# A change to a kernel

A Trainium2 kernel in raw Bass. Each change is traced through the code before it is run; then its result is given, and at the end why.

## The inputs

From the reference program:

~~~python
D_MODEL = 1024
BATCH = 1
SEQ = 512
DEPTH = 1
HEAD_DIM = 64
ROPE_THETA = 10000.0
RMS_EPS = 1e-6
NEG_BIG = -1e30
SWA_HEADS = 8
SWA_KV_HEADS = 2
SWA_WINDOW = 128
SWA_BLOCK = 128
NSA_HEADS = 8
NSA_KV_HEADS = 2
CMP_LEN = 32
CMP_STRIDE = 16
CMP_HIDDEN = 256
SEL_BLOCK = 64
SEL_TOPN = 16
SEL_QCHUNK = 64
NSA_WINDOW = 512
NSA_BLOCK = 128
NSA_N_GATES = 3
KV_W = HEAD_DIM * SWA_KV_HEADS
NKV_W = HEAD_DIM * NSA_KV_HEADS
SPLIT_SIZES = (
    SWA_HEADS * HEAD_DIM, KV_W, KV_W,
    NSA_HEADS * HEAD_DIM,
    NKV_W, NKV_W, NKV_W, NKV_W, NKV_W, NKV_W,
    NSA_HEADS * NSA_N_GATES,
)
IN_WIDTH = sum(SPLIT_SIZES)
MIX_WIDTH = (SWA_HEADS + NSA_HEADS) * HEAD_DIM
PEER_HEADS = 8
N_KEYS = 128
N_EXPERTS = N_KEYS * N_KEYS
PEER_QDIM = 256
PEER_TOPK = 16
PEER_CHUNK = 128
kernel_name = "hymba_swa_sink_nsa_peer_block"
_drawn_inputs = setup_inputs
def setup_inputs(seed: int = 0) -> dict:
    key = jax.random.key(seed)
    ks = jax.random.split(key, 20)
    f32 = jnp.float32
    nrm = lambda k, shape, scale: jax.random.normal(k, shape, f32) * scale
    L = DEPTH
    return {
        "x": nrm(ks[0], (BATCH, SEQ, D_MODEL), 1.0),
        "positions": jnp.broadcast_to(jnp.arange(SEQ, dtype=jnp.int32)[None, :], (BATCH, SEQ)),
        "norm_attn": 1.0 + nrm(ks[1], (L, D_MODEL), 0.02),
        "w_in": nrm(ks[2], (L, D_MODEL, IN_WIDTH), D_MODEL ** -0.5),
        "attn_sinks": nrm(ks[3], (L, SWA_HEADS), 0.5),
        "cmp_k_pos": nrm(ks[4], (L, CMP_LEN, HEAD_DIM), 0.1),
        "cmp_k_w1": nrm(ks[5], (L, CMP_LEN * HEAD_DIM, CMP_HIDDEN), (CMP_LEN * HEAD_DIM) ** -0.5),
        "cmp_k_w2": nrm(ks[6], (L, CMP_HIDDEN, HEAD_DIM), CMP_HIDDEN ** -0.5),
        "cmp_v_pos": nrm(ks[7], (L, CMP_LEN, HEAD_DIM), 0.1),
        "cmp_v_w1": nrm(ks[8], (L, CMP_LEN * HEAD_DIM, CMP_HIDDEN), (CMP_LEN * HEAD_DIM) ** -0.5),
        "cmp_v_w2": nrm(ks[9], (L, CMP_HIDDEN, HEAD_DIM), CMP_HIDDEN ** -0.5),
        "w_out": nrm(ks[10], (L, MIX_WIDTH, D_MODEL), MIX_WIDTH ** -0.5),
        "norm_ffn": 1.0 + nrm(ks[11], (L, D_MODEL), 0.02),
        "peer_w_query": nrm(ks[12], (L, D_MODEL, PEER_HEADS * PEER_QDIM), D_MODEL ** -0.5),
        "peer_sub_keys_1": nrm(ks[13], (L, N_KEYS, PEER_QDIM // 2), (PEER_QDIM // 2) ** -0.5),
        "peer_sub_keys_2": nrm(ks[14], (L, N_KEYS, PEER_QDIM // 2), (PEER_QDIM // 2) ** -0.5),
        "peer_expert_down": nrm(ks[15], (L, N_EXPERTS, D_MODEL), D_MODEL ** -0.5),
        "peer_expert_up": nrm(ks[16], (L, N_EXPERTS, D_MODEL), 0.5),
        "norm_f": 1.0 + nrm(ks[17], (D_MODEL,), 0.02),
    }
def setup_inputs(seed=0):
    import zlib
    import numpy as np
    out = dict(_drawn_inputs(seed))
    spreads = {}
    factors = {'norm_attn': 2.812,
     'attn_sinks': 18.427,
     'cmp_k_pos': 4.063,
     'norm_f': 8.254,
     'cmp_v_pos': 3.284,
     'norm_ffn': 3.609}
    for name, (base, spread) in spreads.items():
        noise = np.random.default_rng([zlib.crc32(name.encode()), seed]).standard_normal(out[name].shape)
        drawn = base * np.exp(spread * noise) if base else spread * noise
        out[name] = __import__('jax').numpy.asarray(drawn.astype(out[name].dtype))
    for name, factor in factors.items():
        out[name] = (out[name] * factor).astype(out[name].dtype)
    return out
~~~

## The kernel

This version passes the check below. Parts that the changes do not touch are left out, as marked.

~~~python
import concourse.bass as bass
from concourse import mybir
from concourse.alu_op_type import AluOpType as ALU
import numpy as np
F32, F32R, BF16 = mybir.dt.float32, mybir.dt.float32r, mybir.dt.bfloat16
U32, I32 = mybir.dt.uint32, mybir.dt.int32
ACT = mybir.ActivationFunctionType
X_AXIS = mybir.AxisListType.X
P = 128
T, D = 512, 1024
KC, TB = D // P, T // P
DH, HALF = 64, 32
HEADS, GROUPS = 8, 2
HPG = HEADS // GROUPS
COLS = 512
N_GATES = 3 * HEADS
CMP_LEN, CMP_STRIDE, CMP_HIDDEN = 32, 16, 256
NC = (T - CMP_LEN) // CMP_STRIDE + 1
LP = CMP_LEN // 2
CP = NC + 1
PH, NK, TOPK = 8, 128, 16
NEG = -1e30
EPS = 1e-6
TILES_IN, TILES_OUT, TILES_Q = 4, 2, 4
TILES = TILES_IN + TILES_OUT + TILES_Q
GC = 8
NG = NK // GC
GB = 4
NGB = NK // GB
TG = 32
NTG = T // TG
PSTEP = 4
DR = 4
E_REST = 2 * PH
E_SLOTS = E_REST + 6
E_GATES = E_REST + 10
E_LAST = E_GATES + NTG
NE = E_LAST + 6
POOL_KEYS = {4: 0, 6: 1, 9: 2, 11: 3, 13: 4, 15: 5, 18: 6, 20: 7}
NSUB = NE // GB
G0 = NE // GC
TWO_PI = 2.0 * np.pi
PI_A = 6.28125
PI_B = float(np.float32(np.round((TWO_PI - PI_A) * 2.0 ** 19) / 2.0 ** 19))
PI_C = float(np.float32(TWO_PI - PI_A - PI_B))
ROUND = 1.5 * 2.0 ** 23
PI_CLAMP = float(np.nextafter(np.float32(np.pi), np.float32(0)))
SWA, SEL, WIN = range(3)
UNITS = [(qb, br, h) for qb in range(TB) for br in (SWA, SEL, WIN) for h in range(HEADS)]
K_OF = {SWA: 0, SEL: 2, WIN: 3}
STEP_QB = 3 * HEADS
def width(qb, br):
    return min(qb + 1, 2) * P if br == SWA else (qb + 1) * P
def tile_used(i):
    if i < TILES_IN:
        return "pj_done", TB * (i + 1)
    if i < TILES_IN + TILES_OUT:
        return "wo_ps", TB * (i - TILES_IN + 1)
    return "q_ps", 4 * (i - TILES_IN - TILES_OUT + 1)
def banks_before(g):
    return (g - G0) * 8 + NSUB * 8
def f32(ap):
    return ap.bitcast(F32)
def build(nc, x, pos, params, consts, consts_b, wts, wgate, w1, w2, subkeys, normf, down, up, y):
    at = [16512]
    def size(shape, dt):
        return int(np.prod(shape[1:])) * (2 if dt == BF16 else 4)
    def place(name, shape, dt, offset):
        return nc.alloc_sbuf_tensor_at(name, shape, dt, offset=offset)
    def sb(name, shape, dt=F32):
        t = place(name, shape, dt, at[0])
        at[0] += (size(shape, dt) + 31) // 32 * 32
        return t
# ... lines 74 to 93 left out
    nt = sb("nt", [P, TB])
    base = at[0]
    w_raw = [sb(f"w_raw{i}", [P, KC, COLS]) for i in range(2)]
    w_lo = [place(f"w_lo{i}", [P, KC, COLS], F32R, base + i * 16384) for i in range(2)]
    w_hi = [sb(f"w_hi{i}", [P, KC, COLS], F32R) for i in range(2)]
    q_g1 = place("q_g1", [P, 2, HPG, T], F32, base + 16384)
    after_w = at[0]
    xs = sb("xs", [P, TB, D])
    mixed = xs
# ... lines 103 to 107 left out
    gexp = sb("gexp", [P, TB, N_GATES])
    stage = at[0]
    cos2 = sb("cos2", [P, TB, 2, HALF])
    sin2 = sb("sin2", [P, TB, 2, HALF])
# ... lines 112 to 114 left out
    red2 = sb("red2", [P, TB, HALF])
    scratch = at[0]
    rp_c = [sb(f"rp_c{i}", [P, COLS]) for i in range(2)]
    rp_s = [sb(f"rp_s{i}", [P, COLS]) for i in range(2)]
    roped = [sb(f"roped{i}", [P, COLS]) for i in range(2)]
    wg_at = at[0]
    wg_raw = sb("wg_raw", [P, KC, N_GATES])
    wg_lo = place("wg_lo", [P, KC, N_GATES], F32R, wg_at)
# ... lines 123 to 126 left out
    gexp_T = place("gexp_T", [N_GATES, T], F32, scratch + 10 * 1024)
    end_proj = at[0]
    at[0] = stage
    pr = [sb(f"pr{i}", [P, COLS]) for i in range(3)]
    pt = [sb(f"pt{i}", [P, COLS]) for i in range(3)]
    o_tmp = sb("o_tmp", [P, COLS])
    c_sc = sb("c_sc", [P, TB, HEADS, CP])
    c_pT = sb("c_pT", [P, GROUPS, P])
    assert at[0] <= end_proj
    at[0] = end_proj
    hid_T = [sb(f"hid_T{i}", [GROUPS * NC, CMP_HIDDEN]) for i in range(2)]
    hid = sb("hid", [P, GROUPS * 2, CP])
# ... lines 139 to 148 left out
    c_sum = sb("c_sum", [P, TB, HEADS])
    c_coef = sb("c_coef", [P, TB, HEADS])
    assert at[0] <= 229368, at[0]
    at[0] = after_w
    cand = sb("cand", [P, TB, TOPK, TOPK])
    candw = sb("candw", [P, TB, TOPK * TOPK])
    hit_0 = [sb(f"hit0{s}", [P, TB, TOPK, TOPK]) for s in range(2)]
    assert at[0] == after_w + 16384
    q_sb = [sb(f"q_sb{i}", [P, T]) for i in range(2)]
    sk = sb("sk", [P, 2, NK])
    work = [sb(f"work{i}", [P, TB, NK]) for i in range(2)]
    tv = [[sb(f"tv{r}{s}", [P, TB, TOPK]) for s in range(2)] for r in range(2)]
    ti = [[sb(f"ti{r}{s}", [P, TB, TOPK], U32) for s in range(2)] for r in range(2)]
    tif = [[sb(f"tif{r}{s}", [P, TB, TOPK]) for s in range(2)] for r in range(2)]
    posn = sb("posn", [P, TB, TOPK], U32)
    pab = [[sb(f"pab{r}{s}", [P, TB, TOPK], U32) for s in range(2)] for r in range(2)]
    hit = [hit_0, [sb(f"hit1{s}", [P, TB, TOPK, TOPK]) for s in range(2)]]
    sl_r = [sb(f"sl_r{i}", [P, T]) for i in range(2)]
    score = sb("score", [P, TB, PH, TOPK])
    key = [sb(f"key{s}", [P, TB, PH, TOPK]) for s in range(2)]
    g_sum = sb("g_sum", [P, TB, PH])
    at[0] = slots = max(at[0], base + 11 * NK * TG * 2 + 2 * NGB * TG * GB * 4)
    sl_key = [sb(f"sl_key{s}", [P, T], BF16) for s in range(2)]
    sl_g = [sb(f"sl_g{i}", [P, T], BF16) for i in range(3)]
    assert at[0] <= 229368, at[0]
    tail = (229368 - 7 * 4096) // 32 * 32
    assert at[0] <= tail, (at[0], tail)
    at[0] = tail
    f_raw = [sb(f"f_raw{i}", [P, KC, P]) for i in range(2)]
    f_lo = [sb(f"f_lo{i}", [P, KC, P], F32R) for i in range(2)]
    f_hi = [sb(f"f_hi{i}", [P, KC, P], F32R) for i in range(2)]
    f_act = [sb(f"f_act{i}", [P, T]) for i in range(2)]
    at[0] = base
    iota_k = sb("iota_k", [P, NK, TG], BF16)
    oh = [[sb(f"oh{r}{i}", [P, NK, TG], BF16) for i in range(2)] for r in range(2)]
    gp = [[sb(f"gp{r}{i}", [P, NK, TG], BF16) for i in range(3)] for r in range(2)]
    ev = [sb(f"ev{i}", [P, NGB, TG, GB]) for i in range(2)]
    assert at[0] <= slots, (at[0], slots)
    at[0] = base
    d_raw = sb("d_raw", [P, DR, KC, P])
    d_lo = place("d_lo", [P, DR, KC, P], F32R, base)
    d_hi = sb("d_hi", [P, 2, KC, P], F32R)
    u_raw = sb("u_raw", [P, DR, D])
    u_hi = sb("u_hi", [P, GC, D], F32R)
    u_lo = sb("u_lo", [P, GC, D], F32R)
    w_e_hi = sb("w_e_hi", [P, GC, T], F32R)
    w_e_lo = sb("w_e_lo", [P, GC, T], F32R)
    a_early = place("a_early", [P, GC, T], F32, base)
    g_early = place("g_early", [P, T, GB], F32, base + DR * D * 4)
    g_sb = sb("g_sb", [P, 2, T, GB])
    a_sb = sb("a_sb", [P, 2, T])
    assert at[0] <= 229368, at[0]
    nf = place("nf", [P, D], F32, base)
    junk = place("junk", [P, D], F32, after_w + 16384)
    gates_dram = nc.dram_tensor("gates_dram", (P, NTG, NGB, TG * GB), F32, kind="Internal").ap()
    act_dram = nc.dram_tensor("act_dram", (NE, P, T), F32, kind="Internal").ap()
    bank = [nc.alloc_psum_tensor(f"bank{i}", [P, 512], F32) for i in range(8)]
    sems = {}
    def S(name):
        if name not in sems:
            sems[name] = nc.alloc_semaphore(name)
        return sems[name]
    x_v = x.rearrange("(b p) d -> b p d", p=P)
    y_v = y.rearrange("(b p) d -> b p d", p=P)
    with nc.Block() as block:
        @block.sync
        def _(sp):
# ... lines 216 to 220 left out
            sp.dma_start(posi[:], pos).then_inc(S("const_loaded"), 16)
            sp.dma_start(cstb[:], consts_b[:, 0:384]).then_inc(S("const_loaded"), 16)
            sp.dma_start(wg_raw[:], wgate.rearrange("p (k c) -> p k c", k=KC)).then_inc(S("wg_loaded"), 16)
            def early_down(f, r):
                if not (isinstance(f, int) and f < 2):
                    sp.wait_ge(S("f_lo_done"), f - 1)
                sp.dma_start(f_raw[r][:], down[bass.ts(f, 1)].rearrange("o p (k e) -> p (o k) e", k=KC))\
                    .then_inc(S(f"f_loaded{r}"), 16)
            for i in range(TILES_IN + TILES_OUT + 2):
# ... lines 230 to 234 left out
                w_i = wts[i].rearrange("p (k c) -> p k c", k=KC)
                if i == 0:
                    sp.dma_start(w_raw[0][:, 0:KC // 2], w_i[:, 0:KC // 2]).then_inc(S("w0_loaded"), 16)
                    sp.dma_start(w_raw[0][:, KC // 2:], w_i[:, KC // 2:]).then_inc(S("w_loaded0"), 16)
                else:
                    sp.dma_start(w_raw[i % 2][:], w_i).then_inc(S(f"w_loaded{i % 2}"), 16)
                if i == TILES_IN + TILES_OUT:
                    sp.wait_ge(S("mixed_done"), 1)
                    sp.dma_start(sk[:], subkeys.rearrange("p (s k) -> p s k", s=2)).then_inc(S("sk_loaded"), 16)
            for f in range(E_GATES + 1):
                if f == 0:
                    sp.wait_ge(S("mixed_done"), 1)
                early_down(f, f % 2)
                if f in (4, 8):
                    i = TILES - 2 + (f == 8)
                    used, count = tile_used(i - 2)
                    sp.wait_ge(S(used), count)
                    sp.dma_start(w_raw[i % 2][:], wts[i].rearrange("p (k c) -> p k c", k=KC))\
                      .then_inc(S(f"w_loaded{i % 2}"), 16)
                if f == E_REST + 1:
                    sp.wait_ge(S("q_ps"), 2 * PH)
                    sp.dma_start(iota_k[:], consts_b[:, 384:384 + NK * TG].rearrange("p (k t) -> p k t", t=TG))\
                      .then_inc(S("iota_loaded"), 16)
            with sp.Fori(0, NTG // 2) as o:
                for r in range(2):
                    i = o * 2 + r
                    early_down(i + E_GATES + 1, 1 - r)
            def early_up(n, c):
                if n >= 1:
                    sp.wait_ge(S("u_lo_done"), (n - 1) * GB + c + 1)
                sp.dma_start(u_raw[:, c], up[n * GB + c]).then_inc(S(f"us_loaded{c}"), 16)
            def early_acts(n):
                h = slice(n % 2 * GB, n % 2 * GB + GB)
                if n >= 2:
                    sp.wait_ge(S("w_done"), (n - 1) * GB)
                sp.dma_start(a_early[:, h], act_dram[n * GB:(n + 1) * GB].rearrange("e p t -> p e t"))\
                  .then_inc(S(f"as_loaded{n % 2}"), 16)
                if n == 0:
                    for r in range(2):
                        sp.wait_ge(S(f"ev_stored{r}"), 16 * (NTG // 2))
                else:
                    sp.wait_ge(S("w_done"), n * GB)
                sp.dma_start(g_early[:].rearrange("p (i t) k -> p i (t k)", i=NTG), gates_dram[:, :, n])\
                  .then_inc(S("gs_loaded"), 16)
            sp.wait_ge(S("gate_mm"), NTG * (TG // PSTEP))
            for n in range(2):
                for c in range(GB):
# ... lines 282 to 297 left out
            def loads(g, c):
                e = g * GC + c
                if not (isinstance(g, int) and e < NE + DR):
                    sp.wait_ge(S("pd_done"), e - NE - DR + 1)
                sp.dma_start(d_raw[:, c % DR], down[bass.ts(e, 1)].rearrange("o p (k e) -> p (o k) e", k=KC))\
                  .then_inc(S(f"d_loaded{c % DR}"), 16)
                sp.wait_ge(S("u_lo_done"), e - DR + 1)
                sp.dma_start(u_raw[:, c % DR], up[bass.ts(e, 1)].rearrange("o p d -> p (o d)"))\
                  .then_inc(S(f"u_loaded{c % DR}"), 16)
                if c % GB == 0:
                    b = c // GB
                    sp.wait_ge(S("w_done"), e - GB)
                    sp.dma_start(g_sb[:, b].rearrange("p (i t) k -> p i (t k)", i=NTG),
                                 gates_dram[:, :, bass.ts(g * 2 + b, 1)].rearrange("p i o x -> p i (o x)"))\
                      .then_inc(S(f"g_loaded{b}"), 16)
            for c in range(GC):
                loads(G0, c)
            with sp.Fori(G0 + 1, NG) as g:
                for c in range(GC):
                    loads(g, c)
            sp.wait_ge(S("pd_done"), NK - NE)
            sp.dma_start(nf[:], normf.partition_broadcast(P).rearrange("p o d -> p (o d)")).then_inc(S("nf_loaded"), 16)
            for b in range(TB):
# ... lines 321 to 324 left out
        def _(pool):
# ... lines 326 to 336 left out
            def early_low(f, r):
                pool.wait_ge(S("f_hi_done"), f + 1)
                nc.gpsimd.tensor_tensor(f_lo[r][:], f_raw[r][:], f32(f_hi[r][:]), ALU.subtract)\
                    .then_inc(S("f_lo_done"), 1)
            def chosen_keys(hd):
                r = hd % 2
                for s in range(2):
                    pool.wait_ge(S("hit_eq"), 2 * hd + s + 1)
                    nc.gpsimd.tensor_tensor(
                        hit[r][s][:], hit[r][s][:],
                        tif[r][s][:].unsqueeze(2).broadcast_to([P, TB, TOPK, TOPK]), ALU.mult)\
                        .then_inc(S("hit_done"), 1)
            def w_low(i, part):
                k = slice(part * 3, min(part * 3 + 3, KC))
                if i < 8:
                    pool.wait_ge(S("w_hi_done"), i + 1)
                else:
                    pool.wait_ge(S("w_part_hi"), (i - 8) * 3 + part + 1)
                ins = nc.gpsimd.tensor_tensor(w_lo[i % 2][:, k], w_raw[i % 2][:, k], f32(w_hi[i % 2][:, k]),
                                              ALU.subtract)
                ins.then_inc(S("w_part_lo"), 1)
            for part in range(3):
                w_low(6, part)
# ... lines 360 to 371 left out
        def _(act):
            def split_w(i):
                act.wait_ge(S(f"w_loaded{i % 2}"), 16 * (i // 2 + 1))
                if i >= 2:
                    used, count = tile_used(i - 2)
                    act.wait_ge(S(used), count)
                nc.scalar.activation(w_hi[i % 2][:], w_raw[i % 2][:], ACT.Copy).then_inc(S("w_hi_done"), 1)
            def split_w_part(i, part):
                k = slice(part * 3, min(part * 3 + 3, KC))
                if part == 0:
                    act.wait_ge(S(f"w_loaded{i % 2}"), 16 * (i // 2 + 1))
                    used, count = tile_used(i - 2)
                    act.wait_ge(S(used), count)
                nc.scalar.activation(w_hi[i % 2][:, k], w_raw[i % 2][:, k], ACT.Copy).then_inc(S("w_part_hi"), 1)
# ... lines 386 to 402 left out
            def evac_hi(rep, gain):
                for k in range(KC):
                    if rep == 0 and k == KC // 2:
                        act.wait_ge(S("w_loaded0"), 16)
                        nc.scalar.activation(w_hi[0][:, k:], w_raw[0][:, k:], ACT.Copy).then_inc(S("w_hi_done"), 1)
                    act.wait_ge(S("hT_ps"), rep * KC + k + 1)
                    nc.scalar.activation(h_hi[:, k], bank[k][:], ACT.Copy,
                                         **({} if gain is None else {"scale": gain[:, k:k + 1]}))\
                      .then_inc(S("h_hi_done"), 1)
# ... lines 412 to 420 left out
            for i, (dst, src) in enumerate(((sin2, red), (cos2, red2))):
                for half in range(2):
                    nc.scalar.activation(dst[:, :, half], src[:], ACT.Sin,
                                         scale=-1.0 if i == 0 and half == 0 else 1.0).then_inc(S("tables"), 1)
            def evac_T(u):
                n, b = divmod(u, TB)
                act.wait_ge(S("tT_done"), u + 1)
                src = bank[4 + u % 2][:].rearrange("p (j t) -> p j t", j=4)
                if n < 2:
                    nc.scalar.activation(qT[:, n, :, b * P:(b + 1) * P], src, ACT.Copy, scale=DH ** -0.5)\
                      .then_inc(S("evT"), 1)
                else:
                    nc.scalar.activation(kT[:, :, b * P:(b + 1) * P], src, ACT.Copy).then_inc(S("evT"), 1)
# ... lines 434 to 491 left out
            def early_high(f, r):
                act.wait_ge(S(f"f_loaded{r}"), (f - r) * 8 + 16)
                if not (isinstance(f, int) and f < 2):
                    act.wait_ge(S("f_ps"), f - 1)
                nc.scalar.activation(f_hi[r][:], f_raw[r][:], ACT.Copy).then_inc(S("f_hi_done"), 1)
            def early_gelu(f, r):
                act.wait_ge(S("f_ps"), f + 1)
                if not (isinstance(f, int) and f < 2):
                    act.wait_ge(S(f"f_stored{r}"), (f - r) * 8)
                nc.scalar.activation(f_act[r][:], bank[6 + r][:], ACT.Gelu).then_inc(S("f_gelu"), 1)
                act.wait_ge(S("f_gelu"), f + 1)
                act.dma_start(act_dram[bass.ts(f, 1)].rearrange("o p t -> p (o t)"), f_act[r][:])\
                   .then_inc(S(f"f_stored{r}"), 16)
# ... lines 505 to 524 left out
            def evac_gates(i, r, q):
                n = i * (TG // PSTEP) + q
                act.wait_ge(S("gate_mm"), n + 1)
                if q == 0:
                    wait_slot(i, r)
                src = bank[2 + q % 4][:].rearrange("p (t b k) -> p t b k", t=PSTEP, k=GB)
                dst = ev[r][:, :, q * PSTEP:(q + 1) * PSTEP].rearrange("p b t k -> p t b k")
                nc.scalar.activation(dst, src, ACT.Copy).then_inc(S("ev_full"), 1)
            def wait_slot(i, r):
                if not (isinstance(i, int) and i < 2):
                    act.wait_ge(S(f"ev_stored{r}"), (i - r) * 8)
            def gate_step(i, r):
                f = i + E_GATES
                early_high(f, r)
                early_gelu(f - 1, 1 - r)
                for q in range(TG // PSTEP):
                    evac_gates(i, r, q)
                act.wait_ge(S("ev_full"), (i + 1) * (TG // PSTEP))
                act.dma_start(gates_dram[:, bass.ts(i, 1)].rearrange("p o b x -> p (o b) x"),
                              ev[r][:].rearrange("p b t k -> p b (t k)"))\
                   .then_inc(S(f"ev_stored{r}"), 16)
# ... lines 546 to 550 left out
            def early_u_high(n, c):
                act.wait_ge(S(f"us_loaded{c}"), 16 * (n + 1))
                if n >= 2:
                    act.wait_ge(S("pu_done"), 8 * (n - 1))
                nc.scalar.activation(u_hi[:, n % 2 * GB + c], u_raw[:, c], ACT.Copy).then_inc(S("u_hi_done"), 1)
# ... lines 556 to 566 left out
            def d_high(g, c):
                e = g * GC + c
                act.wait_ge(S(f"d_loaded{c % DR}"), ((g - G0) * 2 + c // DR + 1) * 16)
                if not (isinstance(g, int) and e < NE + 2):
                    act.wait_ge(S("pd_done"), e - NE - 1)
                nc.scalar.activation(d_hi[:, c % 2], d_raw[:, c % DR], ACT.Copy).then_inc(S("d_hi_done"), 1)
# ... lines 573 to 594 left out
        def _(dve):
            done = [0]
            def link(ins):
                done[0] += 1
                ins.then_inc(S("dve_link"), 1)
                dve.wait_ge(S("dve_link"), done[0])
            V = nc.vector
            def split_w(i):
                dve.wait_ge(S("w_hi_done"), i + 1)
                V.tensor_tensor(w_lo[i % 2][:], w_raw[i % 2][:], f32(w_hi[i % 2][:]), ALU.subtract)\
                 .then_inc(S("w_lo_done"), 1)
            def rstd_of(n, b):
                i = n * TB + b
                c = slice(b, b + 1)
                dve.wait_ge(S("ssq_done"), i + 1)
                V.tensor_scalar(ms[:, c], ssq[:, c], 1.0 / D, EPS, ALU.mult, ALU.add).then_inc(S("ms_done"), 1)
                dve.wait_ge(S("root_done"), i + 1)
                link(V.reciprocal(rstd[:, c], rt[:, c]))
                link(V.tensor_tensor(nt[:, c], rstd[:, c], rstd[:, c], ALU.mult))
                link(V.tensor_tensor(nt[:, c], nt[:, c], ms[:, c], ALU.mult))
                link(V.tensor_scalar(nt[:, c], nt[:, c], -0.5, 1.5, ALU.mult, ALU.add))
                link(V.tensor_tensor(rstd[:, c], rstd[:, c], nt[:, c], ALU.mult))
            def scale_rows(n, b):
                rstd_of(n, b)
                V.tensor_scalar(xs[:, b], xt[:, b], rstd[:, b:b + 1], None, ALU.mult).then_inc(S("xs_done"), 1)
            def final_rows(b):
                rstd_of(2, b)
                if b == 0:
                    dve.wait_ge(S("nf_loaded"), 16)
                V.scalar_tensor_tensor(xt[:, b], xt[:, b], rstd[:, b:b + 1], nf[:], ALU.mult, ALU.mult)\
                 .then_inc(S("y_done"), 1)
            def evac_lo(rep, gain):
                for k in range(KC):
# ... lines 628 to 635 left out
                    else:
                        V.scalar_tensor_tensor(h_lo[:, k], bank[k][:], gain[:, k:k + 1], f32(h_hi[:, k]),
                                               ALU.mult, ALU.subtract).then_inc(S("h_lo_done"), 1)
            for b in range(TB):
                scale_rows(0, b)
# ... lines 641 to 659 left out
            for t in (red, red2):
                V.tensor_scalar(t[:], t[:], PI_CLAMP, -PI_CLAMP, ALU.min, ALU.max).then_inc(S("angles"), 1)
            dve.wait_ge(S("tables"), 4)
            heads = lambda ap: ap.rearrange("p (h f d) -> p h f d", h=HEADS, f=2)
            for u in range(12):
# ... lines 665 to 672 left out
                for half in range(2):
                    ins = V.tensor_tensor(heads(rp_s[u % 2][:])[:, :, half], ps[:, :, 1 - half],
                                          sin2[:, b, half].unsqueeze(1).broadcast_to([P, HEADS, HALF]), ALU.mult)
                ins.then_inc(S("pj_free"), 1)
                dve.wait_ge(S("pj_free"), u + 1)
                if u >= 2:
# ... lines 679 to 721 left out
            def finish(gi):
# ... lines 723 to 739 left out
                if br == SWA:
                    V.tensor_tensor(out_a, o, co, ALU.mult).then_inc(S("o_free"), 1)
                else:
                    V.tensor_tensor(o_tmp[:].rearrange("p (h d) -> p h d", h=HEADS), o, co, ALU.mult)\
# ... lines 744 to 747 left out
            for s in range(len(UNITS) + 12):
                qb, in_qb = divmod(s, STEP_QB)
                if s < len(UNITS):
# ... lines 751 to 776 left out
                    if s in (7, 8):
                        dve.wait_ge(S("c_exp"), 1)
                        for q in range(2 * s - 14, 2 * s - 12):
                            c_q = c_sc[:, q, :, 0:NC]
                            V.tensor_tensor(c_q, c_q, cmp_vis[:, q, 0:NC].unsqueeze(1).broadcast_to([P, HEADS, NC]),
                                            ALU.mult).then_inc(S("c_p"), 1)
                    if s == 9:
                        dve.wait_ge(S("c_p"), TB)
# ... lines 785 to 819 left out
            LOW = -3.0e38
            def keys_of(hd):
                r = hd % 2
                for s in range(2):
                    dve.wait_ge(S("hit_done"), 2 * hd + s + 1)
                    V.tensor_reduce(key[s][:, :, hd], hit[r][s][:], X_AXIS, ALU.add).then_inc(S("key_done"), 1)
            def top16(vals, idx, src, tmp):
                for b in range(TB):
                    V.max(vals[b][:, 0:8], src[b]).then_inc(S("top_a"), 1)
                top_count[0] += TB
                for b in range(TB):
# ... lines 831 to 833 left out
                for b in range(TB):
                    dve.wait_ge(S("top_b"), top_count[0] - TB + b + 1)
                    V.max(vals[b][:, 8:16], tmp[b]).then_inc(S("top_c"), 1)
                for b in range(TB):
                    dve.wait_ge(S("top_c"), top_count[0] - TB + b + 1)
# ... lines 839 to 841 left out
            for hd in range(PH):
                r = hd % 2
                for s in range(2):
# ... lines 845 to 851 left out
                    top16([tv[r][s][:, b] for b in range(TB)], [ti[r][s][:, b] for b in range(TB)],
                          [src[:, b * NK:(b + 1) * NK] for b in range(TB)],
                          [work[s][:, b] for b in range(TB)]).then_inc(S("s_free"), 1)
                dve.wait_ge(S("s_free"), 2 * hd + 2)
                for b in range(TB):
                    V.tensor_tensor(cand[:, b], tv[r][0][:, b].unsqueeze(2).broadcast_to([P, TOPK, TOPK]),
                                    tv[r][1][:, b].unsqueeze(1).broadcast_to([P, TOPK, TOPK]), ALU.add)\
                     .then_inc(S("cand_done"), 1)
                dve.wait_ge(S("cand_done"), TB * (hd + 1))
# ... lines 861 to 864 left out
                V.tensor_copy(tif[r][1][:], ti[r][1][:])
                V.tensor_scalar(pab[r][0][:], posn[:], 4, None, ALU.logical_shift_right)
                link(V.tensor_scalar(pab[r][1][:], posn[:], TOPK - 1, None, ALU.bitwise_and))
                if hd >= 2:
                    dve.wait_ge(S("key_done"), 2 * (hd - 1))
                for s in range(2):
                    V.tensor_tensor(hit[r][s][:].rearrange("p b k r -> p (b k) r"),
                                    pab[r][s][:].rearrange("p b k -> p (b k)").unsqueeze(2)
                                    .broadcast_to([P, TB * TOPK, TOPK]),
                                    iota16.unsqueeze(1).broadcast_to([P, TB * TOPK, TOPK]), ALU.is_equal)\
                     .then_inc(S("hit_eq"), 1)
                if hd >= 1:
                    keys_of(hd - 1)
            link(V.tensor_copy(g_sum[:], score[:, :, :, 0]))
            sv = score[:].rearrange("p b h k -> p (b h) k")
            gv = g_sum[:].rearrange("p b h -> p (b h)").unsqueeze(2).broadcast_to([P, TB * PH, TOPK])
            V.tensor_tensor(sv, sv, gv, ALU.subtract).then_inc(S("score_shift"), 1)
            keys_of(PH - 1)
            dve.wait_ge(S("score_exp"), 1)
            link(V.tensor_reduce(g_sum[:].rearrange("p b h -> p (b h)"), sv, X_AXIS, ALU.add))
            link(V.reciprocal(g_sum[:], g_sum[:]))
            V.tensor_tensor(sv, sv, gv, ALU.mult).then_inc(S("gate_done"), 1)
            dve.wait_ge(S("slot_ps"), 3)
            V.tensor_copy(sl_key[0][:], bank[1][:]).then_inc(S("slot_done"), 1)
            V.tensor_copy(sl_key[1][:], bank[2][:]).then_inc(S("slot_done"), 1)
            link(V.tensor_copy(sl_g[0][:], bank[0][:]))
            link(V.tensor_tensor(sl_r[0][:], bank[0][:], sl_g[0][:], ALU.subtract))
            link(V.tensor_copy(sl_g[1][:], sl_r[0][:]))
            link(V.tensor_tensor(sl_r[1][:], sl_r[0][:], sl_g[1][:], ALU.subtract))
            link(V.tensor_copy(sl_g[2][:], sl_r[1][:]))
            dve.wait_ge(S("iota_loaded"), 16)
            def one_hots(i, r):
                if not (isinstance(i, int) and i < 2):
                    dve.wait_ge(S("gate_mm"), (i - 1) * (TG // PSTEP))
                tok = bass.ts(i, TG)
                cols = lambda t: t[:, tok].unsqueeze(1).broadcast_to([P, NK, TG])
                V.tensor_tensor(oh[r][0][:], iota_k[:], cols(sl_key[0]), ALU.is_equal).then_inc(S("oh_a"), 1)
                V.tensor_tensor(oh[r][1][:], iota_k[:], cols(sl_key[1]), ALU.is_equal)
                dve.wait_ge(S("oh_a"), i + 1)
                for j in range(3):
                    ins = V.tensor_tensor(gp[r][j][:], oh[r][0][:], cols(sl_g[j]), ALU.mult)
                ins.then_inc(S("oh_done"), 1)
            for i in range(2):
                one_hots(i, i)
            with dve.Fori(1, NTG // 2) as o:
                for r in range(2):
                    one_hots(o * 2 + r, r)
            def accumulate(before, n):
                dve.wait_ge(S("pu_done"), before + n + 1)
                o = xt[:, n // 2, (n % 2) * COLS:(n % 2 + 1) * COLS]
                V.tensor_tensor(o, o, bank[4 + n % 4][:], ALU.add).then_inc(S("acc_done"), 1)
            def early_u_low(n, c):
                e, j = n * GB + c, n % 2 * GB + c
                dve.wait_ge(S("u_hi_done"), e + 1)
                V.tensor_tensor(u_lo[:, j], u_raw[:, c], f32(u_hi[:, j]), ALU.subtract).then_inc(S("u_lo_done"), 1)
            def early_weights(n, c):
                e, j = n * GB + c, n % 2 * GB + c
                dve.wait_ge(S("gs_loaded"), 16 * (n + 1))
                dve.wait_ge(S(f"as_loaded{n % 2}"), 16 * (n // 2 + 1))
                V.tensor_tensor(a_early[:, j], a_early[:, j], g_early[:, :, c], ALU.mult).then_inc(S("w_step"), 1)
                dve.wait_ge(S("w_step"), 2 * e + 1)
                V.tensor_copy(w_e_hi[:, j], a_early[:, j]).then_inc(S("w_step"), 1)
                dve.wait_ge(S("w_step"), 2 * e + 2)
                V.tensor_tensor(w_e_lo[:, j], a_early[:, j], f32(w_e_hi[:, j]), ALU.subtract).then_inc(S("w_done"), 1)
            def d_low(g, c):
                e = (g - G0) * GC + c
                dve.wait_ge(S("d_hi_done"), e + 1)
                V.tensor_tensor(d_lo[:, c % DR], d_raw[:, c % DR], f32(d_hi[:, c % 2]), ALU.subtract)\
                 .then_inc(S("d_lo_done"), 1)
            def group(g, last):
                for c in range(GC):
# ... lines 936 to 940 left out
                    if c % GB == 0:
                        dve.wait_ge(S(f"g_loaded{b}"), 16 * (g - G0) + 16)
                    V.tensor_tensor(a_sb[:, c % 2], a_sb[:, c % 2], g_sb[:, b, :, c % GB], ALU.mult)\
                     .then_inc(S("w_step"), 1)
                    dve.wait_ge(S("w_step"), 2 * e + 1)
# ... lines 946 to 949 left out
                    if c < GC - 2:
                        d_low(g, c + 2)
                    elif not last:
                        d_low(g + 1, c + 2 - GC)
                for n in range(8):
                    accumulate(banks_before(g), n)
                    if last and n % 2 == 1:
                        final_rows(n // 2)
            for c in range(GB):
# ... lines 959 to 974 left out
            group(G0, False)
            with dve.Fori(G0 + 1, NG - 1) as g:
                group(g, False)
            group(NG - 1, True)
        @block.tensor
        def _(pe):
            def transposes(rep, src):
                for b in range(TB):
                    if rep != 1:
                        pe.wait_ge(S("xs_done"), (rep // 2) * TB + b + 1)
                    for k in range(KC):
                        t = nc.tensor.transpose(bank[k][:, b * P:(b + 1) * P], src[:, b, k * P:(k + 1) * P], ident)
                        if b == TB - 1:
                            t.then_inc(S("hT_ps"), 1)
            def mm3(out, a_hi, a_lo, b_hi, b_lo, n, last):
                for j, (a, b) in enumerate(((a_hi, b_hi), (a_hi, b_lo), (a_lo, b_hi))):
                    m = nc.tensor.matmul(out, a, b, start=(n == 0 and j == 0), stop=(n == last and j == 2))
                return m
            pe.wait_ge(S("cst_loaded"), 16)
            transposes(0, xs)
            def rope_T(u):
                pe.wait_ge(S("rope_done"), u + 1)
                if u >= 2:
                    pe.wait_ge(S("evT"), u - 1)
                for j in range(4):
                    t = nc.tensor.transpose(bank[4 + u % 2][:, j * P:(j + 1) * P],
                                            roped[u % 2][:, j * P:(j + 1) * P], ident)
                t.then_inc(S("tT_done"), 1)
# ... lines 1003 to 1078 left out
            for s in range(len(UNITS) + 12):
# ... lines 1080 to 1119 left out
                if s < len(UNITS) and in_qb == 10:
# ... lines 1121 to 1123 left out
                    for g in range(GROUPS):
                        t = nc.tensor.transpose(bank[7][:, 256 + g * P:256 + (g + 1) * P],
                                                c_sc[:, qb, g * HPG:(g + 1) * HPG].rearrange("p h c -> p (h c)"), ident)
                    t.then_inc(S("c_T"), 1)
                if s < len(UNITS) and in_qb == 13:
                    pe.wait_ge(S("c_pT_done"), qb + 1)
                    for g in range(GROUPS):
                        m = nc.tensor.matmul(bank[7][:, g * 256:(g + 1) * 256], c_pT[:, g],
                                             vbd[:, g].rearrange("p j d -> p (j d)"), start=True, stop=True)
                    m.then_inc(S("c_o"), 1)
            pe.wait_ge(S("mixed_done"), 1)
            transposes(1, mixed)
            for n in range(2 * TB):
# ... lines 1137 to 1140 left out
                if n >= 4:
                    pe.wait_ge(S("x1_done"), n - 3)
                tok = slice(b * P, (b + 1) * P)
                for k in range(KC):
                    if n == 0:
                        pe.wait_ge(S("h_lo_done"), KC + k + 1)
                    m = mm3(bank[n % 4][:], h_hi[:, k, tok], h_lo[:, k, tok],
                            w_hi[i % 2][:, k], w_lo[i % 2][:, k], k, KC - 1)
                m.then_inc(S("wo_ps"), 1)
# ... lines 1150 to 1152 left out
            def early_score(f, r):
                pe.wait_ge(S("f_lo_done"), f + 1)
                if not (isinstance(f, int) and f < 2):
                    pe.wait_ge(S("f_gelu"), f - 1)
                for k in range(KC):
                    m = mm3(bank[6 + r][:], f_hi[r][:, k], f_lo[r][:, k], h_hi[:, k], h_lo[:, k], k, KC - 1)
                m.then_inc(S("f_ps"), 1)
            def key_scores(v):
                if v >= 4:
                    pe.wait_ge(S("s_free"), v - 3)
                pe.wait_ge(S("q_done"), v + 1)
                for b in range(TB):
                    m = nc.tensor.matmul(bank[2 + v % 4][:, b * NK:(b + 1) * NK],
                                         q_sb[v % 2][:, b * P:(b + 1) * P], sk[:, v % 2], start=True, stop=True)
                m.then_inc(S("s_ps"), 1)
            for v in range(2 * PH):
# ... lines 1169 to 1173 left out
                for k in range(KC):
                    if v == 0:
                        pe.wait_ge(S("h_lo_done"), 2 * KC + k + 1)
                    c = slice((v % 4) * P, (v % 4 + 1) * P)
                    m = mm3(bank[v % 2][:], w_hi[i % 2][:, k, c], w_lo[i % 2][:, k, c],
                            h_hi[:, k], h_lo[:, k], k, KC - 1)
                m.then_inc(S("q_ps"), 1)
                if v >= 1:
                    key_scores(v - 1)
                early_score(v, v % 2)
            key_scores(2 * PH - 1)
            for f in range(E_REST, E_GATES):
                early_score(f, f % 2)
                if f == E_SLOTS:
                    pe.wait_ge(S("gate_done"), 1)
                    pe.wait_ge(S("key_done"), 2 * PH)
                    for n, src in enumerate((score, key[0], key[1])):
                        for b in range(TB):
                            t = nc.tensor.transpose(bank[n][:, b * P:(b + 1) * P],
                                                    src[:, b].rearrange("p h k -> p (h k)"), ident)
                        t.then_inc(S("slot_ps"), 1)
            def gate_rows(i, r):
                pe.wait_ge(S("oh_done"), i + 1)
                for q in range(TG // PSTEP):
                    n = i * (TG // PSTEP) + q
                    if not (isinstance(n, int) and n < 4):
                        pe.wait_ge(S("ev_full"), n - 3)
                    for tt in range(PSTEP):
                        t = q * PSTEP + tt
                        for j in range(3):
                            m = nc.tensor.matmul(bank[2 + q % 4][:, tt * NK:(tt + 1) * NK], oh[r][1][:, :, t],
                                                 gp[r][j][:, :, t], start=(j == 0), stop=(j == 2))
                    m.then_inc(S("gate_mm"), 1)
            for i in range(2):
                gate_rows(i, i)
                early_score(i + E_GATES, i)
            with pe.Fori(1, NTG // 2) as o:
                for r in range(2):
                    gate_rows(o * 2 + r, r)
                    early_score(o * 2 + r + E_GATES, r)
            for f in range(E_LAST, NE):
                early_score(f, f % 2)
            pe.wait_ge(S("ev_full"), NTG * (TG // PSTEP))
            def early_group(n, half):
                for j in range(8):
                    b, side = divmod(j, 2)
                    if not (isinstance(n, int) and n == 0 and j < 4):
                        pe.wait_ge(S("acc_done"), n * 8 + j - 3)
                    elif j == 2:
                        pe.wait_ge(S("f_gelu"), NE)
                    tok, cols = slice(b * P, (b + 1) * P), slice(side * COLS, (side + 1) * COLS)
                    for c in range(GB):
                        if j == 0:
                            pe.wait_ge(S("w_done"), n * GB + c + 1)
                        e = half * GB + c
                        m = mm3(bank[4 + j % 4][:], w_e_hi[:, e, tok], w_e_lo[:, e, tok],
                                u_hi[:, e, cols], u_lo[:, e, cols], c, GB - 1)
                    m.then_inc(S("pu_done"), 1)
            for n in range(2):
                early_group(n, n)
            with pe.Fori(1, NSUB // 2) as o:
                for r in range(2):
                    early_group(o * 2 + r, r)
            def group(g):
                first = isinstance(g, int) and g == G0
                for c in range(GC):
                    e = (g - G0) * GC + c
                    pe.wait_ge(S("d_lo_done"), e + 1)
                    if not (first and c < 2):
                        pe.wait_ge(S("gelu_done"), e - 1)
                    for k in range(KC):
# ... lines 1245 to 1247 left out
                for n in range(8):
                    b, half = divmod(n, 2)
                    pe.wait_ge(S("acc_done"), banks_before(g) + n - 3)
                    tok, cols = slice(b * P, (b + 1) * P), slice(half * COLS, (half + 1) * COLS)
                    for c in range(GC):
                        if n == 0:
                            pe.wait_ge(S("u_lo_done"), g * GC + c + 1)
                            pe.wait_ge(S("w_done"), g * GC + c + 1)
                        m = mm3(bank[4 + n % 4][:], w_e_hi[:, c, tok], w_e_lo[:, c, tok],
                                u_hi[:, c, cols], u_lo[:, c, cols], c, GC - 1)
                    m.then_inc(S("pu_done"), 1)
            group(G0)
            with pe.Fori(G0 + 1, NG) as g:
                group(g)
def constants():
    c = np.zeros((P, 432), np.float32)
    c[:, 0:P] = np.eye(P)
    t = np.arange(T).reshape(TB, P).T
    vis = np.zeros((P, TB, CP), np.float32)
    vis[:, :, :NC] = (np.arange(NC) * CMP_STRIDE + CMP_LEN - 1)[None, None] <= t[:, :, None]
    c[:, 128:256] = np.where(vis > 0, 0.0, NEG).reshape(P, -1)
    c[:, 256:384] = vis.reshape(P, -1)
    c[:, 384:416] = np.float32(10000.0) ** (-np.arange(HALF, dtype=np.float32) / np.float32(HALF))
    c[:, 416:432] = np.arange(TOPK)
    b = np.zeros((P, 384 + NK * TG), np.dtype("bfloat16"))
    b[:, 0:P] = np.eye(P)
    q, k = np.arange(P)[:, None], np.arange(P)[None]
    b[:, P:2 * P] = np.where(k > q, 0.0, NEG)
    b[:, 2 * P:3 * P] = np.where(k <= q, 0.0, NEG)
    b[:, 384:] = np.repeat(np.arange(NK), TG)[None]
    return c, b
def kernel(x, positions, norm_attn, w_in, attn_sinks, cmp_k_pos, cmp_k_w1, cmp_k_w2, cmp_v_pos, cmp_v_w1,
           cmp_v_w2, w_out, norm_ffn, peer_w_query, peer_sub_keys_1, peer_sub_keys_2, peer_expert_down,
           peer_expert_up, norm_f):
    import concourse.bacc as bacc
    from concourse.bass_utils import run_bass_kernel_spmd
    a = lambda v: np.asarray(v)[0]
    kw = HEADS // HPG * DH
    w = a(w_in)
    sizes = [HEADS * DH, kw, kw, HEADS * DH] + [kw] * 6 + [N_GATES]
    qa, ka, va, qb, kc, vc, ks, vs, kw_, vw, gl = np.split(w, np.cumsum(sizes)[:-1], axis=1)
    pairs = lambda q: q.reshape(D, GROUPS, HPG, DH).transpose(0, 2, 1, 3).reshape(D, HEADS * DH)
    tiles = [pairs(qa), pairs(qb), np.concatenate([ka, kc, ks, kw_], 1), np.concatenate([va, vc, vs, vw], 1)]
    for m in (a(w_out), a(peer_w_query)):
        tiles += [m[:, c:c + COLS] for c in range(0, m.shape[1], COLS)]
    chunked = lambda m: m.reshape(KC, P, -1).transpose(1, 0, 2).reshape(P, -1)
    params = np.zeros((P, 96), np.float32)
    params[:, 0:8] = a(norm_attn).reshape(KC, P).T
    params[:, 8:16] = a(norm_ffn).reshape(KC, P).T
    params[:, 16:24] = a(attn_sinks)[None]
    for n, e in enumerate((a(cmp_k_pos), a(cmp_v_pos))):
        params[:, 32 + 32 * n:64 + 32 * n] = np.concatenate([e.T, e.T], 0)
    w1 = lambda m: a(m).reshape(LP, P, CMP_HIDDEN).transpose(1, 0, 2).reshape(P, -1)
    w2 = lambda m: a(m).reshape(2, P, DH).transpose(1, 0, 2).reshape(P, -1)
    c, b = constants()
    arrays = {
        "x_in": a(x), "pos": np.asarray(positions)[0].reshape(TB, P).T, "params": params, "consts": c, "consts_b": b,
        "wts": np.stack([chunked(t) for t in tiles]), "wgate": chunked(gl),
        "w1": np.stack([w1(cmp_k_w1), w1(cmp_v_w1)]), "w2": np.concatenate([w2(cmp_k_w2), w2(cmp_v_w2)], 1),
        "subkeys": np.concatenate([a(peer_sub_keys_1).T, a(peer_sub_keys_2).T], 1),
        "normf": np.asarray(norm_f).reshape(1, D),
        "down": a(peer_expert_down).reshape(NK, P, KC, P).transpose(0, 3, 2, 1).reshape(NK, P, KC * P),
        "up": a(peer_expert_up).reshape(NK, P, D),
    }
    arrays = {k: np.ascontiguousarray(v) for k, v in arrays.items()}
    nc = bacc.Bacc("TRN2", target_bir_lowering=False, num_devices=1)
    ins = [nc.dram_tensor(k, v.shape, mybir.dt.from_np(v.dtype), kind="ExternalInput").ap() for k, v in arrays.items()]
    y = nc.dram_tensor("y", (T, D), F32, kind="ExternalOutput").ap()
    build(nc, *ins, y)
    r = run_bass_kernel_spmd(nc, [arrays], core_ids=[0])
    return r.results[0]["y"].reshape(1, T, D)
~~~

## The check

Each version is built for the chip and then run in the instruction-level simulator with its race detector on. The run must end, and the outputs must be finite and agree with the reference within bounds. A version can fail by a data race, a semaphore race, a deadlock, NaN or inf, wrong values, a read of memory that it has not written, or a refusal by the build. The simulator fills memory that was never written with NaN and refuses most reads of bytes that still belong to an earlier tile. The race detector takes semaphore waits and drains, with what follows from them, as order. Queue order serves between TensorE's matmuls and transposes, except in the row-tile case below; on another engine it does not order a compute instruction's write after an earlier compute instruction's read, whatever the distance. It also counts as data races, when nothing orders them, two engines on one PSUM bank and 32-partition quadrant, reads included; two matmuls from different row tiles of one tiling mode into one bank and quadrant; and two Pool instructions in which different Q7 cores both read or both write the same 16 partitions, the cores being counted from each operand's start partition. A wait on an engine's compute instruction covers its earlier compute instructions. Most reads of SBUF or PSUM bytes last written under another tensor's name are refused, padding included.

## Change 1, to the kernel above

~~~diff
--- before.py
+++ after.py
@@ -167,9 +167,10 @@
     score = sb("score", [P, TB, PH, TOPK])
     key = [sb(f"key{s}", [P, TB, PH, TOPK]) for s in range(2)]
     g_sum = sb("g_sum", [P, TB, PH])
-    at[0] = slots = max(at[0], base + 11 * NK * TG * 2 + 2 * NGB * TG * GB * 4)
-    sl_key = [sb(f"sl_key{s}", [P, T], BF16) for s in range(2)]
-    sl_g = [sb(f"sl_g{i}", [P, T], BF16) for i in range(3)]
+    at[0] = slots = max(at[0], base + (8 * TG + 1) * NK * 2 + 2 * NGB * TG * GB * 4)
+    sl_key = [sb(f"sl_key{s}", [P, T]) for s in range(2)]
+    sl_g = [sb(f"sl_g{i}", [P, T]) for i in range(3)]
+    sl_b = [sb(f"sl_b{i}", [P, T], BF16) for i in range(3)]
     assert at[0] <= 229368, at[0]
     tail = (229368 - 7 * 4096) // 32 * 32
     assert at[0] <= tail, (at[0], tail)
@@ -179,9 +180,9 @@
     f_hi = [sb(f"f_hi{i}", [P, KC, P], F32R) for i in range(2)]
     f_act = [sb(f"f_act{i}", [P, T]) for i in range(2)]
     at[0] = base
-    iota_k = sb("iota_k", [P, NK, TG], BF16)
-    oh = [[sb(f"oh{r}{i}", [P, NK, TG], BF16) for i in range(2)] for r in range(2)]
-    gp = [[sb(f"gp{r}{i}", [P, NK, TG], BF16) for i in range(3)] for r in range(2)]
+    iota_k = sb("iota_k", [P, NK], BF16)
+    oh = [sb(f"oh{r}", [P, TG, NK], BF16) for r in range(2)]
+    gp = [[sb(f"gp{r}{i}", [P, TG, NK], BF16) for i in range(3)] for r in range(2)]
     ev = [sb(f"ev{i}", [P, NGB, TG, GB]) for i in range(2)]
     assert at[0] <= slots, (at[0], slots)
     at[0] = base
@@ -253,7 +254,7 @@
                       .then_inc(S(f"w_loaded{i % 2}"), 16)
                 if f == E_REST + 1:
                     sp.wait_ge(S("q_ps"), 2 * PH)
-                    sp.dma_start(iota_k[:], consts_b[:, 384:384 + NK * TG].rearrange("p (k t) -> p k t", t=TG))\
+                    sp.dma_start(iota_k[:], consts_b[:, 384:384 + NK])\
                       .then_inc(S("iota_loaded"), 16)
             with sp.Fori(0, NTG // 2) as o:
                 for r in range(2):
@@ -887,28 +888,29 @@
             dve.wait_ge(S("slot_ps"), 3)
             V.tensor_copy(sl_key[0][:], bank[1][:]).then_inc(S("slot_done"), 1)
             V.tensor_copy(sl_key[1][:], bank[2][:]).then_inc(S("slot_done"), 1)
-            link(V.tensor_copy(sl_g[0][:], bank[0][:]))
+            link(V.tensor_copy(sl_b[0][:], bank[0][:]))
+            link(V.tensor_copy(sl_g[0][:], sl_b[0][:]))
             link(V.tensor_tensor(sl_r[0][:], bank[0][:], sl_g[0][:], ALU.subtract))
-            link(V.tensor_copy(sl_g[1][:], sl_r[0][:]))
+            link(V.tensor_copy(sl_b[1][:], sl_r[0][:]))
+            link(V.tensor_copy(sl_g[1][:], sl_b[1][:]))
             link(V.tensor_tensor(sl_r[1][:], sl_r[0][:], sl_g[1][:], ALU.subtract))
-            link(V.tensor_copy(sl_g[2][:], sl_r[1][:]))
+            link(V.tensor_copy(sl_b[2][:], sl_r[1][:]))
+            link(V.tensor_copy(sl_g[2][:], sl_b[2][:]))
             dve.wait_ge(S("iota_loaded"), 16)
-            def one_hots(i, r):
-                if not (isinstance(i, int) and i < 2):
+            def one_hots(i):
+                r = i % 2
+                if i >= 2:
                     dve.wait_ge(S("gate_mm"), (i - 1) * (TG // PSTEP))
-                tok = bass.ts(i, TG)
-                cols = lambda t: t[:, tok].unsqueeze(1).broadcast_to([P, NK, TG])
-                V.tensor_tensor(oh[r][0][:], iota_k[:], cols(sl_key[0]), ALU.is_equal).then_inc(S("oh_a"), 1)
-                V.tensor_tensor(oh[r][1][:], iota_k[:], cols(sl_key[1]), ALU.is_equal)
-                dve.wait_ge(S("oh_a"), i + 1)
-                for j in range(3):
-                    ins = V.tensor_tensor(gp[r][j][:], oh[r][0][:], cols(sl_g[j]), ALU.mult)
-                ins.then_inc(S("oh_done"), 1)
-            for i in range(2):
-                one_hots(i, i)
-            with dve.Fori(1, NTG // 2) as o:
-                for r in range(2):
-                    one_hots(o * 2 + r, r)
+                for t in range(TG):
+                    c = slice(i * TG + t, i * TG + t + 1)
+                    V.tensor_scalar(oh[r][:, t], iota_k[:], sl_key[1][:, c], None, ALU.is_equal)
+                    for j in range(3):
+                        ins = V.tensor_scalar(gp[r][j][:, t], iota_k[:], sl_key[0][:, c], sl_g[j][:, c],
+                                              ALU.is_equal, ALU.mult)
+                    if t % PSTEP == PSTEP - 1:
+                        ins.then_inc(S("oh_done"), 1)
+            for i in range(NTG):
+                one_hots(i)
             def accumulate(before, n):
                 dve.wait_ge(S("pu_done"), before + n + 1)
                 o = xt[:, n // 2, (n % 2) * COLS:(n % 2 + 1) * COLS]
@@ -1193,16 +1195,16 @@
                                                     src[:, b].rearrange("p h k -> p (h k)"), ident)
                         t.then_inc(S("slot_ps"), 1)
             def gate_rows(i, r):
-                pe.wait_ge(S("oh_done"), i + 1)
                 for q in range(TG // PSTEP):
                     n = i * (TG // PSTEP) + q
+                    pe.wait_ge(S("oh_done"), n + 1)
                     if not (isinstance(n, int) and n < 4):
                         pe.wait_ge(S("ev_full"), n - 3)
                     for tt in range(PSTEP):
                         t = q * PSTEP + tt
                         for j in range(3):
-                            m = nc.tensor.matmul(bank[2 + q % 4][:, tt * NK:(tt + 1) * NK], oh[r][1][:, :, t],
-                                                 gp[r][j][:, :, t], start=(j == 0), stop=(j == 2))
+                            m = nc.tensor.matmul(bank[2 + q % 4][:, tt * NK:(tt + 1) * NK], oh[r][:, t],
+                                                 gp[r][j][:, t], start=(j == 0), stop=(j == 2))
                     m.then_inc(S("gate_mm"), 1)
             for i in range(2):
                 gate_rows(i, i)
@@ -1269,12 +1271,12 @@
     c[:, 256:384] = vis.reshape(P, -1)
     c[:, 384:416] = np.float32(10000.0) ** (-np.arange(HALF, dtype=np.float32) / np.float32(HALF))
     c[:, 416:432] = np.arange(TOPK)
-    b = np.zeros((P, 384 + NK * TG), np.dtype("bfloat16"))
+    b = np.zeros((P, 384 + NK), np.dtype("bfloat16"))
     b[:, 0:P] = np.eye(P)
     q, k = np.arange(P)[:, None], np.arange(P)[None]
     b[:, P:2 * P] = np.where(k > q, 0.0, NEG)
     b[:, 2 * P:3 * P] = np.where(k <= q, 0.0, NEG)
-    b[:, 384:] = np.repeat(np.arange(NK), TG)[None]
+    b[:, 384:] = np.arange(NK)[None]
     return c, b
 def kernel(x, positions, norm_attn, w_in, attn_sinks, cmp_k_pos, cmp_k_w1, cmp_k_w2, cmp_v_pos, cmp_v_w1,
            cmp_v_w2, w_out, norm_ffn, peer_w_query, peer_sub_keys_1, peer_sub_keys_2, peer_expert_down,
~~~

### Trace

1. The hunks, in the diff's order.
   - Layout: `slots` takes a new maximum. `sl_key` and `sl_g` become F32, and three BF16 tiles `sl_b` are added.
   - `iota_k` shrinks to [P, NK]. `oh` is one tile per parity, token-major, and `gp` is token-major. `ev` therefore moves down.
   - The SP load of `iota_k` takes 128 columns.
   - DVE: the gate split goes through `sl_b`. `one_hots` uses `tensor_scalar` with pointer scalars and is fully unrolled. `oh_a` is gone and `oh_done` rises 8 times per `i`.
   - PE `gate_rows` waits `oh_done` per `q` and reads `oh[r][:, t]` and `gp[r][j][:, t]`.
   - Constants: `b` becomes (P, 512).

2. Does the space fit? Offsets are taken from `base`. `after_w` is 65536. `cand`, `candw` and `hit_0` end at 81920, `q_sb` at 86016, `sk` at 87040 and `work` at 91136. `tv`, `ti` and `tif` end at 94208, `posn` at 94464, `pab` at 95488, `hit1` at 103680 and `sl_r` at 107776. `score` ends at 109824, `key` at 113920 and `g_sum` at 114048. The formula gives 257*128*2 + 32768 = 65792 + 32768 = 98560, so `slots` is 114048 (before: 90112 + 32768 = 122880). The slot tiles take 5*2048 + 3*1024 = 13312 and end at 127360. Before, they ended at 128000, so the `tail` assertion holds. The one-hot phase ends at 98560, below `slots`.

3. New phase map: `iota_k` 0..256, `oh0` 256..8448, `oh1` 8448..16640, the six `gp` tiles 16640..65792, `ev0` 65792..82176, `ev1` 82176..98560. Before, `ev0` was 90112..106496 and `ev1` was 106496..122880. The `ev` tiles have moved by about 24 KiB, so every neighbour in time over the new bytes needs checking.

4. Are the earlier users of the new bytes finished? The iota load follows `sp.wait_ge(S("q_ps"), 2 * PH)`, after the last use of `w_raw` and `w_lo`. The `ev` writes on ACT follow `gate_mm`, which follows `oh_done`, which on DVE follows the top-k work and `slot_ps`. Pool's work on `hit` is awaited in `keys_of` through `hit_done`. PE's reads of `q_sb` and `sk` precede its gate matmuls. No conflict comes from that side. `sl_key` at 114048 covers attention-phase bytes, whose users end before `mixed_done`.

5. Are the new vector operands legal and the values right? `tensor_scalar(gp..., iota_k, sl_key[0][:, c], sl_g[j][:, c], is_equal, mult)` has two [P,1] scalars, both F32, and the Trainium skill requires only that two pointer scalars share a dtype. Keys 0..127 are exact in bf16 and fp32. `sl_g` holds values rounded through `sl_b`, so writing the product as bf16 loses nothing. The remainder subtraction still uses the rounded value. Matmul roles stay: key1 is stationary and key0 times the gate is moving. Each operand is [128,128] for output columns `tt * NK`. The values agree.

6. Are the DVE reads ordered? The `sl_key` copies precede seven linked instructions, and a wait on a later one covers them. `sl_b[0]` is linked before `sl_g[0]` is copied from it, and likewise for 1 and 2. `iota_loaded` is awaited. PSUM bank 0 is read by DVE after `slot_ps` 3, and PE next writes banks 2 to 5 only after `oh_done`. Closed.

7. Do the `oh_done` counts match? For i=0, t=3 gives 1 and t=31 gives 8. PE at i=0, q=0 waits 1, and at q=7 waits 8. For i=7, q=3 it waits 60, and DVE has raised 56 plus 4 after t=15. The last is 128 on both sides. The increment on the last `gp` covers the preceding `oh` and `gp` writes. The reuse wait at i=2 is `gate_mm` 8, all of row group 0. At i=15 it is 112, row groups through 13, the last user of parity 1. PE's progress at i needs only DVE's i, so no cycle appears. The removed `oh_a` wait protected the read of `oh[r][0]` by the product; that intermediate no longer exists.

8. Which tensors come next over the `ev` bytes? From `base`: `d_raw` 0..16384, `d_hi` to 24576, `u_raw` to 40960, `u_hi` to 73728, `u_lo` to 106496, `w_e_hi` to 122880, `w_e_lo` to 139264. `a_early` is 0..16384 and `g_early` 16384..24576. Each `u_hi` or `u_lo` entry is 4096 bytes. Formerly `ev0` was exactly `u_lo[4..7]`, written in subgroup n=1, and `ev1` was `w_e_hi`, whose first write follows `gs_loaded`. Now `u_lo[0]` is 73728..77824, inside `ev0`. `u_lo[2]` at 81920..86016 crosses into `ev1`, and `u_lo[3]` is inside `ev1`. `u_hi[6]` and `u_hi[7]` also meet `ev0`.

9. Is the write of `u_lo[0]` ordered after the last store from `ev0`? The store is on ACT's DMA queue at i=14: `act.dma_start(gates_dram..., ev[r]...)`, with `ev_stored0`. Its earlier completions are awaited only by `wait_slot`. At i=14 `wait_slot` needs 112, stores through i=12, and i=15 waits on the other parity. Nothing printed on ACT waits for the i=14 or i=15 store.
   The write side is `early_u_low(0, 0)`: it waits `u_hi_done` 1, then writes `u_lo[:, 0]`. `u_hi_done` 1 comes from `early_u_high(0, 0)`, which waits `us_loaded0` 16 and has no `pu_done` wait for n=0. `us_loaded0` comes from `early_up(0, 0)`, which has no wait of its own for n=0. SP stands before it at `gate_mm` 128. That tells of matmuls, not of evacuation nor of DMA completion.
   ACT's order puts the evacuations before `u_hi_done` and so orders them. The DMA that reads `ev` completes on its own semaphore; issue on ACT gives no completion.

10. Does SP's `ev_stored` wait help? It is inside `early_acts(0)`, after the activation load: `sp.wait_ge(S(f"ev_stored{r}"), 16 * (NTG // 2))`. The body of the `for n in range(2)` / `for c in range(GB)` loop is left out, so the place of `early_acts(0)` relative to `early_up(0, c)` is not printed. The nesting puts the `c` loop directly under `n`, which fits row loads first and activations later. In the old layout n=0 wrote only bytes of `gp`, covered by `gate_mm` 128, so no `ev_stored` order was needed there. For n=1, `early_up(1, c)` would follow `early_acts(0)`, which also covers the new `u_hi[6..7]`. ACT lines 546-550 and 556-566 are also left out; a wait there would close the gap, but none was required before.

11. Remaining overlaps. `a_early`, `g_early` and `u_raw` land on `iota_k`, `oh` and `gp`, whose last use precedes `gate_mm` 128. `w_e_hi` and `w_e_lo` land on `sl_key`, `sl_g` and `sl_b`; their writes follow `as_loaded0`, issued after `gate_mm` 128, which follows every DVE read of the slot tiles. These close.

12. Weighing: the arithmetic, operands and semaphore counts hold, and the build has room. What remains is DVE writing `u_lo[0]` over `ev0` while its last store to `gates_dram` can still be reading. On the printed waits nothing orders the two; an unprinted `ev_stored` wait ahead of the first subgroup would. The forecast is a data race, met when the first `early_u_low` runs.

Verdict before the run: it fails with a data race (chance of passing: 12 in 100).

### Result

The version failed with a data race.

~~~text
RaceCondition: Single-core race (core 0)
WRITE(u_lo_187) without proper synchronization with prior op READ(ev0_180) that updates ev_stored0 to 128, but this WRITE only waited on ev_stored0 >= 112. The prior op is SDMA packets on HWDGE queue of Activation (qActDynamicHW) engines 0,1,2,3,4,5,6,7,8,9,10,11,12,13,14,15 (#54 on engine 0).
Prior Instruction I-1828 : ACT DMACopy out=[dt.float32@gates_dram_set:R[Activation_tmp_1826][[65536, 128], [1, 4096]], R64[Activation_bcreg1_lo:Activation_bcreg1_hi]] in=[dt.float32@ev0_180_set:[[4096, 128], [1, 4096]], R64[Activation_bcreg1_lo:Activation_bcreg1_hi]] queue=qActDynamicHW mode=Copy oob_is_err=True cce_op=AluOpType.bypass single_packet=False ant_dge_precooked=True  update:S[ev_stored0]+=16
Current Instruction I-6386 : DVE TensorTensor wait:S[u_hi_done]>=1 out=[dt.float32r@u_lo_187_set:[[8192, 128], [1, 1024]]] in=[dt.float32@u_raw_185_set:[[4096, 128], [1, 1024]], dt.float32@u_hi_186_set:[[8192, 128], [1, 1024]]] op=AluOpType.subtract  update:S[u_lo_done]++1
~~~

## Trying a fix

Step 9 found it: the `u_lo` WRITE (I-6386) meets the last `ev0` store, which brings `ev_stored0` to 128, while only 112 was awaited. A repair must order both parities' last stores before DVE's first `u_lo` write; waiting on DVE delays no `u_raw` load.

~~~diff
--- before.py
+++ after.py
@@ -912,4 +912,6 @@
             for i in range(NTG):
                 one_hots(i)
+            for r in range(2):
+                dve.wait_ge(S(f"ev_stored{r}"), 16 * (NTG // 2))
             def accumulate(before, n):
                 dve.wait_ge(S("pu_done"), before + n + 1)
~~~

Both waits ask for 128, the total of eight stores per parity, before any `u_lo` write. `early_up(1, c)` waits `u_lo_done`, so the writes of `u_hi[6..7]` follow too. A deadlock is the main new risk, but ACT's stores need only `gate_mm` and the early scores, for which DVE has already raised every `oh_done`. A second overlap in left-out lines could still show; the printed ones close. Chance of passing: 88 in 100.

The patched version passed the check.

The run confirms the repair in the simulator; the patched version was not run on a chip. It cures the fault. "waiting on DVE delays no `u_raw` load" is false: `early_up(1, c)` waits `u_lo_done`. "need only `gate_mm` and the early scores" is false: `early_high` waits `f_loaded` and `early_gelu` waits `f_stored`. "must order both parities' last stores before DVE's first `u_lo` write" is too strict: `ev1` first meets `u_lo[2]`, and a layout that keeps these tiles apart would also serve. The first low splits no longer overlap the last gate stores; no run tested either parity's wait alone.

## Why change 1 failed

By the Trainium skill's page "DMA: Bandwidth & Descriptors", only the full completion count shows that a DMA is over; its issue in ACT's order does not.

Before the change `ev0` lay on `u_lo[4..7]`, written at n=1, likely after SP's wait in `early_acts(0)` (the loop body is left out). `ev1` lay on `w_e_hi`, guarded by `gs_loaded`. A chip could store overwritten gates (not run).

The trace in hindsight. The forecast was right, and step 9 decided it.

Step 6 says "seven linked instructions"; there are eight: three `sl_b` copies, three `sl_g` copies and two subtractions. Step 7's "needs only DVE's `i`" holds for `oh_done` alone; `gate_rows` also waits `ev_full`.

Step 9 says that earlier completions are "awaited only by `wait_slot`"; SP also waits for the full count, as step 10 notes. It also says that `gate_mm` 128 tells "not of evacuation nor of DMA completion". By the waits in `gate_rows` it follows `ev_full` 124 and, through `wait_slot`, a count of 112 on each `ev_stored`; it leaves open only the last evacuations and the last store of each parity.

Step 10 says "n=0 wrote only bytes of `gp`". In the old layout the `u_raw` loads lay on `oh` (24576..40960), `a_early` on `iota_k`, and `w_e_hi[0..3]` on `ev1`.

Steps 4 and 10 leaned on left-out lines. The first run settles the open doubt: no unprinted wait orders the store before the first `early_u_low`. The patched version supplies that wait on DVE.

To carry over. When a resized buffer shifts its neighbours in a hand-placed layout, recompute which earlier and later tensors share the bytes of each moved one. For a tile that a DMA still reads, check that every overlaying write is ordered after that read: for an engine's write, that DMA's full completion count, awaited directly or through other waits, gives this order.
